# A change to a kernel

A Trainium2 kernel in Tile for eight cores. Each change is traced through the code before it is run; then its result is given, and at the end why.

## The inputs

From the reference program:

~~~python
D_MODEL = 1024
BATCH = 1
SEQ = 1024
DEPTH = 1
MEM_LEN = 256
HEAD_DIM = 64
N_DIFF_HEADS = 4
DIFF_V_DIM = 2 * HEAD_DIM
N_FOX_HEADS = 8
N_MEM_HEADS = 4
MEM_HEAD_DIM = D_MODEL // N_MEM_HEADS
D_FF = 4 * D_MODEL
N_BUCKETS = 32
MAX_DISTANCE = 128
Q_BLOCK = 128
EPS = 1e-6
DIFF_QK_W = N_DIFF_HEADS * 2 * HEAD_DIM
DIFF_V_W = N_DIFF_HEADS * DIFF_V_DIM
FOX_W = N_FOX_HEADS * HEAD_DIM
IN_SPLITS = [DIFF_QK_W, DIFF_QK_W, DIFF_V_W, FOX_W, FOX_W, FOX_W, N_FOX_HEADS, D_MODEL, D_MODEL]
IN_COLS = int(sum(IN_SPLITS))
IN_OFFSETS = [int(v) for v in np.cumsum(IN_SPLITS)[:-1]]
kernel_name = "hybrid_diff_fox_gated_block"
_drawn_inputs = setup_float32
def setup_float32(seed: int = 0) -> dict:
    key = jax.random.key(0)
    ks = jax.random.split(key, 24)
    n = lambda k, shape, s: jax.random.normal(k, shape, jnp.float32) * s
    gain = lambda k, shape: 1.0 + 0.02 * jax.random.normal(k, shape, jnp.float32)
    L = DEPTH
    return {
        "x": n(ks[0], (BATCH, SEQ, D_MODEL), 1.0),
        "mem": n(ks[1], (BATCH, MEM_LEN, D_MODEL), 1.0),
        "w_in": n(ks[2], (L, D_MODEL, IN_COLS), D_MODEL ** -0.5),
        "b_forget": 3.0 + n(ks[3], (L, N_FOX_HEADS), 1.0),
        "lambda_q1": n(ks[4], (L, HEAD_DIM), 0.1),
        "lambda_k1": n(ks[5], (L, HEAD_DIM), 0.1),
        "lambda_q2": n(ks[6], (L, HEAD_DIM), 0.1),
        "lambda_k2": n(ks[7], (L, HEAD_DIM), 0.1),
        "g_subln": gain(ks[8], (L, DIFF_V_DIM)),
        "rel_bias": n(ks[9], (N_BUCKETS, N_DIFF_HEADS), 0.5),
        "w_diff_out": n(ks[10], (L, DIFF_V_W, D_MODEL), DIFF_V_W ** -0.5),
        "w_fox_out": n(ks[11], (L, FOX_W, D_MODEL), FOX_W ** -0.5),
        "w_o": n(ks[12], (L, D_MODEL, D_MODEL), D_MODEL ** -0.5),
        "g_mix": gain(ks[13], (L, D_MODEL)),
        "g_mem_q": gain(ks[14], (L, D_MODEL)),
        "g_mem_kv": gain(ks[15], (L, D_MODEL)),
        "w_q_mem": n(ks[16], (L, D_MODEL, D_MODEL), D_MODEL ** -0.5),
        "w_kv_mem": n(ks[17], (L, D_MODEL, 2 * D_MODEL), D_MODEL ** -0.5),
        "w_o_mem": n(ks[18], (L, D_MODEL, D_MODEL), D_MODEL ** -0.5),
        "g_mlp": gain(ks[19], (L, D_MODEL)),
        "w1": n(ks[20], (L, D_MODEL, D_FF), D_MODEL ** -0.5),
        "w2": n(ks[21], (L, D_FF, D_MODEL), D_FF ** -0.5),
        "g_final": gain(ks[22], (D_MODEL,)),
    }
def setup_float32(seed=0):
    import zlib
    import numpy as np
    out = dict(_drawn_inputs(seed))
    spreads = {}
    factors = {'lambda_k1': 4.16,
     'lambda_q2': 4.423,
     'g_subln': 6.323,
     'g_mix': 3.188,
     'g_mem_q': 8.0,
     'g_mem_kv': 8.0,
     'g_mlp': 9.74,
     'g_final': 7.952}
    for name, (base, spread) in spreads.items():
        noise = np.random.default_rng([zlib.crc32(name.encode()), seed]).standard_normal(out[name].shape)
        drawn = base * np.exp(spread * noise) if base else spread * noise
        out[name] = __import__('jax').numpy.asarray(drawn.astype(out[name].dtype))
    for name, factor in factors.items():
        out[name] = (out[name] * factor).astype(out[name].dtype)
    return out
def setup_inputs():
    return {k: jnp.asarray(v).astype(jnp.bfloat16) for k, v in setup_float32(0).items()}
~~~

## The kernel

This version passes the check below. Parts that the changes do not touch are left out, as marked.

~~~python
import math
import numpy as np
import ml_dtypes
import concourse.bass as bass
import concourse.tile as tile
from concourse import mybir
from concourse.kernels.custom_comms.operand import DstId, remote_transfer
from concourse.libnrt import PhysicalAddress, get_dma_mask_from_physical, logical_to_physical_core_id
BF = mybir.dt.bfloat16
F32 = mybir.dt.float32
R32 = mybir.dt.float32r
F16 = mybir.dt.float16
AF = mybir.ActivationFunctionType
OP = mybir.AluOpType
AX = mybir.AxisListType
P = 128
D = 1024
NB = 8
EPS = 1e-6
BIG = 1e30
LAMBDA_INIT = 0.8 - 0.6
GROUPS = [list(range(8))]
ARMS = 256
def input_shard_spec():
    return {
        "rel_bias": (None, ("core_a", "core_b")),
        "b_forget": (None, ("core_a", "core_b", "hbm")),
    }
def _bf(a):
    return np.ascontiguousarray(a.astype(ml_dtypes.bfloat16))
def _buckets(dist):
    dist = np.maximum(dist, 0)
    d = np.maximum(dist, 1).astype(np.float32)
    large = 16 + (np.log(d / np.float32(16)) / np.float32(np.log(128 / 16)) * np.float32(16)).astype(np.int32)
    large = np.minimum(large, 31)
    return np.where(dist < 16, dist, large)
# ... lines 37 to 63 left out
def kernel(tc, ins, outs):
# ... lines 65 to 70 left out
    gscr = nc.dram_tensor("gscr", [1, 384], BF, kind="Internal")
    x = ins["x"][0]
    mem = ins["mem"][0]
    w_in = ins["w_in"][0]
    const = tc.alloc_tile_pool(name="const", bufs=1)
    wpool = tc.alloc_tile_pool(name="wpool", bufs=9)
    psum = tc.alloc_tile_pool(name="psum", bufs=1, space=bass.MemoryType.PSUM)
    turn = {"n": 0, "split": False}
    def bank(cols, dt, name, scores):
        if not turn["split"]:
            scores = turn["n"] % 4 != 3
            turn["n"] += 1
        return psum.tile([P, cols], dt, tag="s" if scores else "o", bufs=6 if scores else 2, name=name)
    def ps(name, scores=False):
        return bank(512, F32, name, scores)
    def psb(name, dt=F16):
        return bank(1024, dt, name, False)
    early = tc.alloc_tile_pool(name="early", bufs=1)
    gmx = const.tile([8, P], BF, name="gmx")
    nc.scalar.dma_start(out=gmx[:], in_=ins["g_mix"][0].rearrange("(k p) -> k p", p=P))
    ohs = const.tile([33, 384], BF, name="ohs")
    nc.scalar.dma_start(out=ohs[:], in_=oh_d[:, :])
    tabs = const.tile([33, 1], BF, name="tabs")
    nc.vector.memset(tabs[:], 1.0)
    nc.scalar.dma_start(out=tabs[0:32, :], in_=ins["rel_bias"][:, :])
    idt = const.tile([P, P], BF, name="idt")
    nc.scalar.dma_start(out=idt[:], in_=cb_d[:, 0:P])
    identb = idt[:]
    xts = [early.tile([P, D], BF, tag="xt", bufs=5, name="xt") for b in range(NB)]
    def load_x(b):
        nc.sync.dma_start(out=xts[b][:], in_=x[b * P:(b + 1) * P, :])
    wb = early.tile([P, NB, 449], BF, tag="wbt", name="wb")
    def wcols(c0, c1, off):
        nc.sync.dma_start(out=wb[:, :, c0:c1], in_=w_in[:, off].rearrange("(k p) c -> p k c", p=P))
    load_x(0)
# ... lines 106 to 120 left out
    QT = early.tile([P, D], R32, name="QT")
    KT = early.tile([P, D], R32, name="KT")
    Vall = early.tile([P, NB, 3, 65], F16, name="Vall")
    zf = early.tile([P, NB], F32, name="zf")
    rx = early.tile([P, NB], F32, name="rx")
    sx = early.tile([P, NB], F32, name="sx")
    nc.vector.memset(Vall[:, :, :, 64:65], 1.0)
    rcs = early.tile([P, P], BF, name="rcs")
    nc.vector.memset(rcs[:], 0.0)
    cs = early.tile([P, P], BF, name="cs")
    nc.vector.memset(cs[:], 0.0)
    CT = early.tile([P, P], BF, name="CT")
    nmax = early.tile([P, 2, NB], F32, name="nmax")
    mpart = early.tile([P, 2, NB, 2], F32, name="mpart")
    logf = early.tile([P, NB], F32, name="logf")
    incl = early.tile([P, NB], F32, name="incl")
    ones8 = early.tile([P, NB], F32, name="ones8")
    nc.vector.memset(ones8[:], 1.0)
    osend = const.tile([P, NB, 192], F16, name="osend")
    orecv = const.tile([P, NB, 192], F16, name="orecv")
    xTs = [None, None]
    order = {}
    lo, hi = slice(0, 64), slice(64, 128)
    bfor = const.tile([P, 1], BF, name="bfor")
    nc.gpsimd.dma_start(out=bfor[:], in_=ins["b_forget"][0:1, :].broadcast_to((P, 1)))
    cb = const.tile([P, cb_np.shape[1]], BF, name="cb")
    nc.sync.dma_start(out=cb[:], in_=cb_d[:, :])
    cf = const.tile([P, 2 * P], F32, name="cf")
    nc.sync.dma_start(out=cf[:], in_=cf_d[:, :])
    gin = const.tile([25, P], BF, name="gin")
    for i, nm in enumerate(("g_mem_q", "g_mem_kv", "g_mlp")):
        nc.gpsimd.dma_start(out=gin[8 * i:8 * i + 8, :], in_=ins[nm][0].rearrange("(k p) -> k p", p=P))
    nc.gpsimd.dma_start(out=gin[24:25, :], in_=ins["g_subln"][:, :])
    lqk = const.tile([P, 4, 64], BF, name="lqk")
    for i, nm in enumerate(("lambda_q1", "lambda_k1", "lambda_q2", "lambda_k2")):
        nc.gpsimd.dma_start(out=lqk[:, i, :], in_=ins[nm][0:1, :].broadcast_to((P, 64)))
    gfin = const.tile([P, D], BF, name="gfin")
    ident = const.tile([P, P], F16, name="ident")
# ... lines 159 to 162 left out
    xown = const.tile([P, D], BF, name="xown")
    nc.sync.dma_start(out=xown[:], in_=x[bass.ds(pid * P, P), :])
    mts = []
    for b in range(2):
        mt = early.tile([P, D], BF, tag="xt", bufs=5, name="mt")
        nc.sync.dma_start(out=mt[:], in_=mem[b * P:(b + 1) * P, :])
        mts.append(mt)
    nc.sync.dma_start(out=gfin[:], in_=ins["g_final"].rearrange("(o d) -> o d", o=1).broadcast_to((P, D)))
    wkv = early.tile([P, NB, 256], BF, name="wkv")
    w_kv = ins["w_kv_mem"][0]
    nc.sync.dma_start(out=wkv[:, :, 0:128], in_=w_kv[:, bass.ds(pid * P, P)].rearrange("(k p) c -> p k c", p=P))
    nc.sync.dma_start(out=wkv[:, :, 128:256], in_=w_kv[:, bass.ds(pid * P + 1024, P)].rearrange("(k p) c -> p k c", p=P))
    def wchunk(src, r0, nk, c0, ncol, name):
        t = wpool.tile([P, nk, ncol], BF, tag="w", name=name)
        h = nk // 2
        for i in range(2):
            r = r0 + i * h * P
            d = nc.sync.dma_start(
                out=t[:, i * h:(i + 1) * h, :], in_=src[r:r + h * P, c0:c0 + ncol].rearrange("(k p) c -> p k c", p=P))
            if len(wdmas) >= 3:
                tc.add_manual_dep(
                    d.ins, wdmas[-3].ins.name, mybir.DependencyInfo(mybir.DependencyClass.Sync, mybir.DependencyReason.DATA),
                    reason="few weight loads in flight")
            wdmas.append(d)
        return t
    wdmas = []
    wg = [wchunk(w_in, 0, 8, 3080 + 512 * i, 512, "wg") for i in range(4)]
    wfox = wchunk(ins["w_fox_out"][0], 0, 4, 0, 1024, "wfox")
    wdif = wchunk(ins["w_diff_out"][0], 0, 4, 0, 1024, "wdif")
    wo = [wchunk(ins["w_o"][0], 512 * i, 4, 0, 1024, "wo") for i in range(2)]
    wq = [wchunk(ins["w_q_mem"][0], 512 * i, 4, 0, 1024, "wq") for i in range(2)]
    wom = [wchunk(ins["w_o_mem"][0], 512 * i, 4, 0, 1024, "wom") for i in range(2)]
    w1 = [wchunk(ins["w1"][0], 0, 8, 512 * i, 512, "w1") for i in range(8)]
    w2 = [wchunk(ins["w2"][0], 1024 * (i % 4), 8, 512 * (i // 4), 512, "w2") for i in range(8)]
    mm = nc.tensor.matmul
    nhalf = const.tile([P, 1], F32, name="nhalf")
    nc.gpsimd.memset(nhalf[:], -0.5)
    epst = const.tile([P, 1], F32, name="epst")
    nc.gpsimd.memset(epst[:], EPS)
    gps = psb("gps", BF)
    nc.tensor.transpose(gps[:, 0:8], gmx[:, :], identb[0:8, 0:8])
    gcm = const.tile([P, 8], F32, name="gcm")
    nc.vector.tensor_scalar(gcm[:], gps[:, 0:8], 32.0, None, op0=OP.mult)
    g_mix = gcm[:]
    wv = early.tile([P, NB, 193], F16, name="wv")
    wqk = early.tile([P, NB, 256], R32, name="wqk")
    def gain(dst, c0, c1, eng):
        eng.tensor_tensor(dst, wb[:, :, c0:c1], g_mix.unsqueeze(2).broadcast_to((P, 8, c1 - c0)), op=OP.mult)
    def after(op, dep, why):
        tc.add_manual_dep(op.ins, dep.ins.name, mybir.DependencyInfo(mybir.DependencyClass.Sync, mybir.DependencyReason.DATA), reason=why)
        return op
    def row_sumsq(src, ss):
        junk = early.tile([P, D], BF, tag="junk", bufs=1, name="junk")
        nc.scalar.activation(junk[:], src[:], AF.Square, accum_out=ss)
    def rstd_of(ss, rs, n):
        ms = early.tile([P, n], F32, tag="ms", bufs=3, name="ms")
        nc.vector.tensor_scalar(ms[:], ss, D * EPS, None, op0=OP.add)
        nc.gpsimd.tensor_tensor(rs, ms[:], nhalf[:].broadcast_to((P, n)), op=OP.pow)
    def rms_rows(src):
        ss = early.tile([P, 1], F32, tag="ss", bufs=3, name="ss")
        rs = early.tile([P, 1], F32, tag="rs", bufs=3, name="rs")
        row_sumsq(src, ss[:])
        nc.gpsimd.tensor_scalar(ss[:], ss[:], D * EPS, None, op0=OP.add)
        nc.gpsimd.tensor_tensor(rs[:], ss[:], nhalf[:], op=OP.pow)
        xn = early.tile([P, D], F16, tag="xn", bufs=3, name="xn")
        order["xn"] = nc.gpsimd.tensor_scalar(xn[:], src[:], rs[:], None, op0=OP.mult)
        return xn
    def transp8(src, name, dt=F16):
        t = psb(name, dt)
        for k in range(8):
            nc.tensor.transpose(t[:, k * P:(k + 1) * P], src[:, k * P:(k + 1) * P], identb if dt == BF else ident)
        return t
    def bcast(g):
        return g.unsqueeze(2).broadcast_to((P, 8, P))
    def split2(dst, src, shape, nm):
        nc.vector.tensor_copy(dst(0), src)
        nc.vector.tensor_tensor(dst(1), src, dst(0), op=OP.subtract)
    bf32 = early.tile([P, 1], F32, name="bf32")
    nc.vector.tensor_copy(bf32[:], bfor[:])
    def xT_block(b):
        hb = b // 4
        if b % 4 == 0:
            xTs[hb] = early.tile([P, NB, 512], R32, tag="big", bufs=2, name="xT")
        tp = transp8(xts[b], "tp", BF)
        dst = xTs[hb][:, :, (b % 4) * P:(b % 4 + 1) * P]
        src = tp[:].rearrange("p (k t) -> p k t", k=8)
        if b in (1, 4):
            nc.scalar.activation(dst, src, AF.Copy)
        else:
            nc.vector.tensor_copy(dst, src)
        row_sumsq(xts[b], sx[:, b:b + 1])
    v_acc = {}
    def v_mm(b):
        lc = slice((b % 4) * P, (b % 4 + 1) * P)
        v_acc[b] = acc = ps("v")
        n = 193 if b < 4 else 192
        for k in range(8):
            mm(acc[:, 0:n], lhsT=xTs[b // 4][:, k, lc].bitcast(BF)[:, 1::2], rhs=wv[:, k, 0:n], start=(k == 0), stop=(k == 7))
    def z_late():
        acc = ps("zl")
        for b in range(4):
            for k in range(8):
                mm(acc[:, b:b + 1], lhsT=xTs[1][:, k, b * P:(b + 1) * P].bitcast(BF)[:, 1::2], rhs=wv[:, k, 192:193], start=(k == 0), stop=(k == 7))
        zt = early.tile([P, 4], F32, name="zt")
        nc.vector.tensor_tensor(zt[:], acc[:, 0:4], rx[:, 4:8], op=OP.mult)
        nc.vector.tensor_scalar(zf[:, 4:8], zt[:], bf32[:], None, op0=OP.add)
    def v_evac(b):
        nc.scalar.activation(
            Vall[:, b, :, 0:64], v_acc[b][:, 0:192].rearrange("p (g d) -> p g d", g=3), AF.Copy, scale=rx[:, b:b + 1])
        if b < 4:
            nc.vector.tensor_scalar(zf[:, b:b + 1], v_acc[b][:, 192:193], rx[:, b:b + 1], bf32[:], op0=OP.mult, op1=OP.add)
    qk_acc = {}
    def qk_mm(hb, t):
        for w0 in ((128, 0)[t],):
            acc = ps("qk", scores=(hb == 1 and t == 1))
            qk_acc[hb, t] = acc
            for k in range(8):
                mm(acc[:], lhsT=wqk[:, k, w0:w0 + 128], rhs=xTs[hb][:, k, :], start=(k == 0), stop=(k == 7))
    rbc = early.tile([P, 2, 512], F32, name="rbc")
    def r_rows():
        split2(lambda j: rcs[:, 8 * j:8 * j + 8], rx[:], [8], "spr")
        rtp = ps("rtp")
        mm(rtp[:, 0:P], lhsT=rcs[:], rhs=identb, start=True, stop=True)
        RT = early.tile([P, P], BF, name="RT")
        order["RT"] = nc.vector.tensor_copy(RT[:], rtp[:, 0:P])
        return RT
    rbps = {}
    def r_bcast(RT, hb):
        rbps[hb] = rbp = ps("rbp")
        for b in range(4):
            mm(rbp[:, b * P:(b + 1) * P], lhsT=sel[0:64, 4 * hb + b, :], rhs=RT[0:64, :], start=True, stop=True)
        nc.scalar.activation(rbc[:, hb, :], rbp[:], AF.Copy)
    def qk_evac(hb):
        c = slice(512 * hb, 512 * hb + 512)
        for (dst, t) in ((KT, 0), (QT, 1)):
            order["qk"] = nc.vector.tensor_tensor(dst[:, c], qk_acc[hb, t][:], rbc[:, hb, :], op=OP.mult)
    def forget():
        za = early.tile([P, NB], F32, name="za")
        nc.scalar.activation(za[:], zf[:], AF.Abs)
        ze = early.tile([P, NB], F32, name="ze")
        nc.scalar.activation(ze[:], za[:], AF.Exp, scale=-1.0)
        zl = early.tile([P, NB], F32, name="zl")
        nc.scalar.activation(zl[:], ze[:], AF.Ln, bias=1.0)
        after(nc.vector.scalar_tensor_tensor(logf[:], zf[:], 0.0, zl[:], op0=OP.min, op1=OP.subtract), order["RT"], "no wait before it")
    def cumul_mm():
        cps = ps("cps")
        mm(cps[:, 0:8], lhsT=cf[:, 0:P], rhs=logf[:], start=True, stop=True)
        mm(cps[:, 8:16], lhsT=cf[:, P:2 * P], rhs=logf[:], start=True, stop=True)
        tot = early.tile([P, NB], F32, name="tot")
        after(nc.vector.tensor_copy(tot[:], cps[:, 8:16]), order["qk"], "behind the queries")
        nc.vector.tensor_tensor_scan(incl[:], ones8[:], tot[:], 0.0, op0=OP.mult, op1=OP.add)
        excl = early.tile([P, NB], F32, name="excl")
        nc.vector.tensor_tensor(excl[:], tot[:], incl[:], op=OP.subtract)
        c8 = early.tile([P, NB], F32, name="c8")
        nc.vector.tensor_tensor(c8[:], excl[:], cps[:, 0:8], op=OP.subtract)
        split2(lambda j: cs[:, 64 + 8 * j:64 + 8 * j + 8], c8[:], [8], "spc")
        c8r = early.tile([P, NB], F32, name="c8r")
        nc.vector.tensor_tensor(c8r[:], c8[:], cs[:, 64:72], op=OP.subtract)
        order["cs"] = nc.vector.tensor_tensor(cs[:, 80:88], c8r[:], cs[:, 72:80], op=OP.subtract)
    def cumul_T():
        ctp = ps("ctp")
        mm(ctp[:, 0:P], lhsT=cs[:], rhs=identb, start=True, stop=True)
        nc.scalar.activation(CT[:], ctp[:, 0:P], AF.Copy)
    sbank, ploc, tloc, slots = {}, {}, {}, {"n": 0}
    def scores(units):
        seqs, views = [], []
        for hd in "df":
            t = ps("s" + hd, scores=True)
            rows = lo if hd == "d" else hi
            ops, off = [], 0
            for i, part in units:
                qs = slice(i * P, (i + 1) * P)
                k0 = part * 512
                k1 = min((i + 1) * P, k0 + 512)
                w = k1 - k0
                o = off - k0
                ops.append((off, off + w, QT[rows, qs], KT[rows, k0:k1]))
                if hd == "d":
                    for kb, hc in ((i - 1, 128), (i, 0)):
                        if k0 <= kb * P < k1:
                            for h in range(2):
                                ops.append((o + kb * P, o + kb * P + P, hank[:, h, hc:hc + P], half[lo, h, :]))
                else:
                    if k1 == (i + 1) * P:
                        for h in range(2):
                            ops.append((off + w - P, off + w, half[hi, 2 + h, :], half[hi, h, :]))
                    for kb in range(k0 // P, k1 // P):
                        ops.append((o + kb * P, o + kb * P + P, sel[hi, kb, :], CT[hi, :]))
                views.append((i, part, hd, t[:, off:off + w]))
                sbank.setdefault((i, hd), []).append((t[:, off:off + w], k0, w))
                off += w
            seqs.append((t, ops))
        for n in range(max(len(ops) for _, ops in seqs)):
            for t, ops in seqs:
                if n < len(ops):
                    mm(t[:, ops[n][0]:ops[n][1]], lhsT=ops[n][2], rhs=ops[n][3], start=(n == 0), stop=(n == len(ops) - 1))
        for i, part, hd, v in views:
            u = "df".index(hd)
            nc.vector.tensor_reduce(mpart[:, u, i, part:part + 1], v, axis=AX.X, op=OP.max)
        if units[0][0] < 4:
            iu = slice(units[0][0], units[-1][0] + 1, 2)
            nc.vector.tensor_scalar(nmax[:, :, iu], mpart[:, :, iu, 0], -0.125, None, op0=OP.mult)
        for i, part, hd, v in views:
            u = "df".index(hd)
            if part == 1:
                nc.vector.tensor_scalar(
                    nmax[:, u, i:i + 1], mpart[:, u, i, 0:1], mpart[:, u, i, 1:2], -0.125, op0=OP.max, op1=OP.mult)
    def probs(blocks):
        if "t" not in slots:
            slots["t"] = early.tile([P, 8, D], F16, tag="big", bufs=2, name="PP")
        for i in blocks:
            for u in range(2):
                slot, off = (2 * u + i // 2, 512 * (i % 2)) if i < 4 else (2 * (i % 2) + u, 0)
                ploc[i, "df"[u]] = slots["t"][:, slot, off:off + (i + 1) * P]
        for part in range(2):
            for i in blocks:
                for u in range(2):
                    for v, k0, w in sbank[i, "df"[u]][part:part + 1]:
                        nc.scalar.activation(ploc[i, "df"[u]][:, k0:k0 + w], v, AF.Exp, scale=0.125, bias=nmax[:, u, i:i + 1])
    def probs_T(blocks, hd):
        t = psb("pT")
        slot = 4 + slots["n"] % 4
        slots["n"] += 1
        dst = slots["t"][:, slot, :]
        n = 0
        for i in blocks:
            for h in hd:
                tloc[i, h] = dst[:, n * P:(n + i + 1) * P]
                for j in range(i + 1):
                    nc.tensor.transpose(t[:, n * P:(n + 1) * P], ploc[i, h][:, j * P:(j + 1) * P], ident)
                    n += 1
        nc.vector.tensor_copy(dst[:, 0:n * P], t[:, 0:n * P])
    def pv(blocks):
        o = ps("o")
        nb = len(blocks)
        seq = []
        for n, i in enumerate(blocks):
            for j in range(i + 1):
                seq.append((195 * n, 195 * n + 130, tloc[i, "d"][:, j * P:(j + 1) * P], Vall[:, j, 0:2, :].rearrange("p a b -> p (a b)"), j == 0, j == i))
            for j in range(i + 1):
                seq.append((195 * n + 130, 195 * n + 195, tloc[i, "f"][:, j * P:(j + 1) * P], Vall[:, j, 2, :], j == 0, j == i))
        for c0, c1, l, r, a, b in seq:
            mm(o[:, c0:c1], lhsT=l, rhs=r, start=a, stop=b)
        o3 = o[:, 0:195 * nb].rearrange("p (g d) -> p g d", g=3 * nb)
        rc = early.tile([P, 6, 1], F32, tag="rc", bufs=2, name="rc")
# ... lines 408 to 411 left out
    with tc.manual_schedule(engines={mybir.EngineType.PE, mybir.EngineType.Activation}):
# ... lines 413 to 415 left out
        grow = const.tile([1, 384], BF, name="grow")
        nc.vector.tensor_copy(grow[:], vps[0:1, 0:384])
        nc.gpsimd.dma_start(out=gscr[:, :], in_=grow[:])
        hank = const.tile([64, 2, 256], BF, name="hank")
# ... lines 420 to 431 left out
        gcol = const.tile([P, 25], F32, name="gcol")
        nc.vector.tensor_copy(gcol[:], gps[:, 0:25])
        gkv32 = const.tile([P, 8], F32, name="gkv32")
# ... lines 435 to 438 left out
        lpr = const.tile([P, 2, 64], F32, name="lpr")
        nc.vector.tensor_tensor(lpr[:], lqk[:, 0::2, :], lqk[:, 1::2, :], op=OP.mult)
        lsum = const.tile([P, 2], F32, name="lsum")
        nc.vector.tensor_reduce(lsum[:], lpr[:], axis=AX.X, op=OP.add)
        lex = const.tile([P, 2], F32, name="lex")
        nc.scalar.activation(lex[:], lsum[:], AF.Exp)
        nlam = const.tile([P, 1], F32, name="nlam")
        nc.vector.scalar_tensor_tensor(nlam[:], lex[:, 1:2], -LAMBDA_INIT, lex[:, 0:1], op0=OP.add, op1=OP.subtract)
        gsub8 = const.tile([P, 1], F32, name="gsub8")
        nc.vector.tensor_scalar(gsub8[:], g_sub, (1.0 - LAMBDA_INIT) * math.sqrt(128.0), None, op0=OP.mult)
        hTo = const.tile([P, NB, P], F16, name="hTo")
        xTo = const.tile([P, NB, P], BF, name="xTo")
# ... lines 451 to 470 left out
        RT = r_rows()
# ... lines 472 to 475 left out
        junk1 = early.tile([P, 1], F32, name="junk1")
        nc.scalar.activation(junk1[:], epst[:], AF.Exp)
        qk_evac(0)
        cumul_mm()
        r_bcast(RT, 1)
        tp = transp8(xown, "tpx", BF)
        after(nc.vector.tensor_copy(xTo[:], tp[:].rearrange("p (k t) -> p k t", k=8)), order["cs"], "behind the running sums")
        v_mm(5)
        v_evac(5)
        tph = transp8(xn_own, "tpo")
        v_mm(6)
        cumul_T()
        nc.scalar.activation(hTo[:], tph[:].rearrange("p (k t) -> p k t", k=8), AF.Copy)
        hgain = nc.gpsimd.tensor_tensor(hTo[:], hTo[:], bcast(g_mix), op=OP.mult)
        v_evac(6)
        turn["split"] = True
        scores([(0, 0), (2, 0)])
        scores([(1, 0)])
        scores([(3, 0)])
        xn_mem = [rms_rows(mts[b]) for b in range(2)]
        qk_mm(1, 0)
        probs([0, 2])
        probs([1])
        probs([3])
        qk_mm(1, 1)
        qk_evac(1)
        v_mm(7)
        v_evac(7)
        sig = const.tile([P, 2, NB, P], F16, name="sig")
        def gate(n, fs=range(4), acc=None, scores=False):
            acc = acc or ps("gate", scores)
            for f in fs:
                for k in range(8):
                    mm(acc[:, f * P:(f + 1) * P], lhsT=wg[n][:, k, f * P:(f + 1) * P], rhs=hTo[:, k, :], start=(k == 0), stop=(k == 7))
            return acc
        def gate_evac(n, acc):
            gi, hf = n // 2, n % 2
            th = const.tile([P, 512], F32, tag="ge", bufs=1, name="ge")
            nc.scalar.activation(th[:], acc[:], AF.Tanh, scale=0.5)
            nc.gpsimd.tensor_scalar(
                sig[:, gi, 4 * hf:4 * hf + 4, :].rearrange("p f t -> p (f t)"), th[:], 0.5, 0.5, op0=OP.mult, op1=OP.add)
        memT = early.tile([P, NB, 256], F16, name="memT")
        wkg = early.tile([P, NB, 256], F16, tag="wbt", name="wkg")
        after(nc.gpsimd.tensor_tensor(wkg[:], wkv[:], g_kv.unsqueeze(2).broadcast_to((P, 8, 256)), op=OP.mult), order["xn"], "behind the short ones")
        probs_T([0, 1], "df")
        probs_T([2], "df")
        probs_T([3], "df")
        scores([(4, 0)])
        scores([(4, 1)])
# ... lines 525 to 528 left out
        for i in range(5, 8):
# ... lines 530 to 535 left out
            if i == 5:
                for b in range(2):
                    tp = transp8(xn_mem[b], "tpm")
                    if b:
                        nc.scalar.activation(memT[:, :, b * P:(b + 1) * P], tp[:].rearrange("p (k t) -> p k t", k=8), AF.Copy)
                    else:
                        nc.vector.tensor_copy(memT[:, :, b * P:(b + 1) * P], tp[:].rearrange("p (k t) -> p k t", k=8))
            if i == 6:
                kvmine = const.tile([P, 512], F16, name="kvmine")
                kvall = const.tile([P, 8, 512], F16, name="kvall")
                acc = ps("kacc")
                for k in range(8):
                    mm(acc[:, 0:256], lhsT=wkg[:, k, 0:128], rhs=memT[:, k, :], start=(k == 0), stop=(k == 7))
                nc.vector.tensor_copy(kvmine[:, 0:256], acc[:, 0:256])
                acc = ps("vacc")
                for b in range(2):
                    for k in range(8):
                        mm(acc[:, b * P:(b + 1) * P], lhsT=memT[:, k, b * P:(b + 1) * P], rhs=wkg[:, k, 128:256], start=(k == 0), stop=(k == 7))
                nc.vector.tensor_copy(kvmine[:, 256:512], acc[:, 0:256])
            if i == 7:
                g0 = gate(0, scores=True)
            pv([i - 1])
        for hd in "df":
            probs_T([7], hd)
        gate_evac(0, g0)
        g1 = gate(1, range(2), scores=True)
        pv([7])
        after(nc.gpsimd.tensor_scalar(gfin[:], gfin[:], 32.0, None, op0=OP.mult), order["xn"], "behind the short ones")
        turn["split"] = False
        gate(1, range(2, 4), g1)
        gate_evac(1, g1)
        g2 = gate(2)
    with tc.collective(replica_groups=GROUPS, shared_outs=[kvall[:], orecv[:]], sems=2) as cc:
        inc = cc.remote_dma_broadcast_einops(kvall[:], kvmine[:], remote_sem=cc.sems[0], repeat="R p f -> S p R f")
        inc2 = cc.remote_dma_broadcast_einops(orecv[:], osend[:], remote_sem=cc.sems[1], rearrange="R p S f -> S p R f")
        cc.wait_inc(cc.sems[1], inc2, acquire=[orecv[:]])
        cc.wait_inc(cc.sems[0], inc, acquire=[kvall[:]])
    early.release()
    late = tc.alloc_tile_pool(name="late", bufs=1, reuse_waits="tile")
    def rstd_late(dst, ss, d, n):
        ms = late.tile([P, n], F32, tag="msl", bufs=2, name="msl")
        nc.vector.tensor_scalar(ms[:], ss, d * EPS, None, op0=OP.add)
        nc.gpsimd.tensor_tensor(dst, ms[:], nhalf[:].broadcast_to((P, n)), op=OP.pow)
    ones = late.tile([P, 1], BF, name="ones")
    nc.gpsimd.memset(ones[:], 1.0)
    near = late.tile([P, 3, D], BF, name="near")
    far = late.tile([P, 4, D], BF, name="far")
    ybT = late.tile([P, 4, P], F16, name="ybT")
    yaT = late.tile([P, 4, P], F16, name="yaT")
    mT = late.tile([P, NB, P], F16, name="mT")
    def proj_T(w, rhs, name, between=None):
        banks = [ps(name), ps(name)]
        for kh in range(2):
            if kh and between:
                between()
            for hf in range(2):
                for f in range(4):
                    c = (4 * hf + f) * P
                    for k in range(4):
                        mm(banks[hf][:, f * P:(f + 1) * P], lhsT=w[kh][:, k, c:c + P], rhs=rhs[:, 4 * kh + k, :],
                           start=(kh == 0 and f == 0 and k == 0), stop=(kh == 1 and f == 3 and k == 3))
        return banks
    def resid(banks, prev, g, nm, dt):
        xT = late.tile([P, NB, P], F32, tag=nm + "x", name=nm + "x")
        xg = late.tile([P, NB, P], dt, tag="xg", name=nm + "g")
        xs = late.tile([P, NB, P], BF, tag="xs", name=nm + "s")
        for hf in range(2):
            sl = slice(4 * hf, 4 * hf + 4)
            nc.vector.tensor_tensor(xT[:, sl, :], banks[hf][:].rearrange("p (f t) -> p f t", f=4), prev[:, sl, :], op=OP.add)
            nc.vector.tensor_tensor(xg[:, sl, :], xT[:, sl, :], g[:, sl].unsqueeze(2).broadcast_to((P, 4, P)), op=OP.mult)
            nc.scalar.activation(xs[:, sl, :], xT[:, sl, :], AF.Square)
        return xT, xg, xs
    def sumsq(xs, nm):
        sp = ps(nm)
        for k in range(8):
            mm(sp[:, 0:1], lhsT=xs[:, k, :], rhs=ones[:], start=(k == 0), stop=(k == 7))
        return sp
    with tc.manual_schedule(engines={mybir.EngineType.PE, mybir.EngineType.Activation}):
        dd = late.tile([P, 4, P], F32, name="dd")
        nc.vector.scalar_tensor_tensor(dd[:], orecv[:, 1::2, 0:128], nlam[:], orecv[:, 0::2, 0:128], op0=OP.mult, op1=OP.add)
        sq = late.tile([P, 4, P], F32, name="sq")
        s4 = late.tile([P, 4], F32, name="s4")
        nc.vector.tensor_tensor(sq[:], dd[:], dd[:], op=OP.mult)
        nc.vector.tensor_reduce(s4[:], sq[:], axis=AX.X, op=OP.add)
        r4 = late.tile([P, 4], F32, name="r4")
        rstd_late(r4[:], s4[:], 128, 4)
        tp = psb("ybt")
        yb = late.tile([P, NB, 64], F16, name="yb")
        nc.scalar.activation(yb[:], orecv[:, :, 128:192], AF.Copy)
        for k in range(4):
            nc.tensor.transpose(tp[:, k * P:(k + 1) * P], yb[:, 2 * k:2 * k + 2, :].rearrange("p a b -> p (a b)"), ident)
        nc.scalar.activation(ybT[:].rearrange("p k t -> p (k t)"), tp[:, 0:512], AF.Copy)
        gate_evac(2, g2)
        gate_evac(3, gate(3))
        ya = late.tile([P, 4, P], F16, name="ya")
        nc.vector.tensor_tensor(ya[:], dd[:], r4[:].unsqueeze(2).broadcast_to((P, 4, P)), op=OP.mult)
        def branch(w, rhs, hf, name):
            acc = ps(name)
            for f in range(4):
                for k in range(4):
                    mm(acc[:, f * P:(f + 1) * P], lhsT=w[:, k, (4 * hf + f) * P:(4 * hf + f + 1) * P], rhs=rhs[:, k, :], start=(k == 0), stop=(k == 3))
            return acc
        mbs = []
        for hf in range(2):
            bps = branch(wfox, ybT, hf, "bps")
            mb = late.tile([P, 512], F32, tag="mb", bufs=2, name="mb")
            nc.vector.tensor_tensor(mb[:], bps[:], sig[:, 1, 4 * hf:4 * hf + 4, :].rearrange("p f t -> p (f t)"), op=OP.mult)
            mbs.append(mb)
        tp = psb("yat")
        for k in range(4):
            nc.tensor.transpose(tp[:, k * P:(k + 1) * P], ya[:, k, :], ident)
        nc.scalar.activation(yaT[:].rearrange("p k t -> p (k t)"), tp[:, 0:512], AF.Copy, scale=gsub8[:])
        for hf in range(2):
            aps = branch(wdif, yaT, hf, "aps")
            ma = late.tile([P, 512], F32, tag="ma", bufs=2, name="ma")
            nc.vector.tensor_tensor(ma[:], aps[:], sig[:, 0, 4 * hf:4 * hf + 4, :].rearrange("p f t -> p (f t)"), op=OP.mult)
            nc.vector.tensor_tensor(mT[:, 4 * hf:4 * hf + 4, :].rearrange("p f t -> p (f t)"), ma[:], mbs[hf][:], op=OP.add)
        x1, x1g, x1s = resid(proj_T(wo, mT, "wo_"), xTo, g_mq, "x1", F16)
        rs1 = late.tile([P, 1], F32, name="rs1")
        nrs1 = late.tile([P, 1], F32, name="nrs1")
        def norm1():
            sp = sumsq(x1s, "ss1")
            rstd_late(rs1[:], sp[:, 0:1], D, 1)
            nc.vector.tensor_scalar(rs1[:], rs1[:], 2.0, None, op0=OP.mult)
            nc.vector.tensor_scalar(nrs1[:], rs1[:], -1.0, None, op0=OP.mult)
        qbk = proj_T(wq, x1g, "q_", norm1)
        qT = late.tile([P, NB, P], F16, tag="qT", name="qT")
        pm = late.tile([P, 4, 256], F16, name="pm")
        mx4 = late.tile([P, 4], F32, name="mx4")
        nb4 = late.tile([P, 4], F32, name="nb4")
        sm4 = late.tile([P, 4], F32, name="sm4")
        rc4 = late.tile([P, 4], F32, name="rc4")
        pT = late.tile([P, 8, P], F16, name="pT")
        oT = late.tile([P, NB, P], F16, tag="mT", name="oT")
# ... lines 670 to 708 left out
        aT = late.tile([P, 32, P], BF, name="aT")
        def up(c, acc, kh):
            for f in range(4):
                for k in range(4 * kh, 4 * kh + 4):
                    mm(acc[:, f * P:(f + 1) * P], lhsT=w1[c][:, k, f * P:(f + 1) * P], rhs=x2g[:, k, :],
                       start=(kh == 0 and f == 0 and k == 0), stop=(kh == 1 and f == 3 and k == 7))
        def relu2(c, acc):
            rl = late.tile([P, 512], BF, tag="rl", bufs=2, name="rl")
            nc.scalar.activation(rl[:], acc[:], AF.Relu)
            return nc.vector.tensor_tensor(aT[:, 4 * c:4 * c + 4, :].rearrange("p f t -> p (f t)"), rl[:], rl[:], op=OP.mult)
# ... lines 719 to 724 left out
        for c in range(2, 8):
            acc = ps("u")
            up(c, acc, 0)
            up(c, acc, 1)
            last = relu2(c, acc)
            if c < 4:
                ms = nc.gpsimd.memset((near, far)[c - 2][:], 0.0)
                tc.add_manual_dep(
                    ms.ins, last.ins.name, mybir.DependencyInfo(mybir.DependencyClass.Sync, mybir.DependencyReason.DATA),
                    reason="the queue is free from here")
        sp2 = sumsq(x2s, "ss2")
        ms2 = late.tile([P, 1], F32, name="ms2")
        nc.vector.tensor_scalar(ms2[:], sp2[:, 0:1], 1.0 / D, EPS, op0=OP.mult, op1=OP.add)
        rs2 = late.tile([P, 1], F32, name="rs2")
        nc.vector.reciprocal(rs2[:], ms2[:])
        x2b = late.tile([P, NB, P], BF, tag="qT", name="x2b")
        nc.vector.tensor_copy(x2b[:], x2[:])
        tp = psb("x2r", BF)
        for k in range(8):
            nc.tensor.transpose(tp[:, k * P:(k + 1) * P], x2b[:, k, :], identb)
        x2r = late.tile([P, D], BF, tag="sq", name="x2r")
        nc.vector.tensor_copy(x2r[:], tp[:])
        sqw = late.tile([P, 1], F32, name="sqw")
        nc.scalar.activation(sqw[:], epst[:], AF.Sqrt)
        yT = late.tile([P, NB, P], BF, tag="xg", name="yT")
        y = late.tile([P, D], F32, tag="x1x", name="y")
        yg = late.tile([P, D], F32, tag="x2x", name="yg")
        groups = ((0, 4), (4, 7), (7, 8))
        ssy = late.tile([P, len(groups)], F32, name="ssy")
        sb = late.tile([P, 1], F32, name="sb")
        sy = late.tile([P, 1], F32, name="sy")
        ry = late.tile([P, 1], F32, name="ry")
        junk = late.tile([P, D], BF, tag="dd", name="junkl")
        mine = late.tile([P, D], BF, name="mine")
        for h in range(2):
            t = slice(64 * h, 64 * h + 64)
            for g, (f0, f1) in enumerate(groups):
                n = f1 - f0
                yp = ps("y")
                for k in range(32):
                    for f in range(f0, f1):
                        w = w2[4 * (f // 4) + k // 8]
                        mm(yp[:, (f - f0) * 64:(f - f0 + 1) * 64], lhsT=w[:, k % 8, f % 4 * P:(f % 4 + 1) * P], rhs=aT[:, k, t],
                           start=(k == 0 and f == f0), stop=(k == 31 and f == f1 - 1))
                nc.vector.tensor_copy(yT[:, f0:f1, t], yp[:, 0:64 * n].rearrange("p (f t) -> p f t", f=n))
                tp = psb("yt", BF)
                for f in range(f0, f1):
                    nc.tensor.transpose(tp[0:64 * h + 64, (f - f0) * P:(f - f0 + 1) * P], yT[:, f, 0:64 * h + 64], identb)
                c = slice(f0 * P, f1 * P)
                nc.vector.scalar_tensor_tensor(y[t, c], tp[t, 0:n * P], rs2[t], x2r[t, c], op0=OP.mult, op1=OP.add)
                nc.scalar.activation(junk[t, c], y[t, c], AF.Square, accum_out=ssy[t, g:g + 1])
                nc.vector.tensor_tensor(yg[t, c], y[t, c], gfin[t, c], op=OP.mult)
                if g == 1:
                    nc.vector.scalar_tensor_tensor(sb[t], ssy[t, 0:1], D * EPS, ssy[t, 1:2], op0=OP.add, op1=OP.add)
            nc.scalar.activation(sy[t], ssy[t, 2:3], AF.Sqrt, bias=sb[t])
            nc.vector.reciprocal(ry[t], sy[t])
            nc.vector.tensor_scalar(mine[t, 0:640], yg[t, 0:640], ry[t], None, op0=OP.mult)
            nc.scalar.activation(mine[t, 640:D], yg[t, 640:D], AF.Copy, scale=ry[t])
    halves = (slice(0, 64), slice(64, P))
    with tc.collective(replica_groups=GROUPS, shared_outs=[near[:], far[:]], sems=4) as cc:
        for arm in tc.SwitchCoreId([mybir.EngineType.Pool], n=ARMS):
            rank = arm.logical % 8
            src = int(arm) % 128
            dst = logical_to_physical_core_id(arm.logical % 128 - rank, arm.node_id_4, trn_type="TRN2")
            if rank:
                to = PhysicalAddress.from_phys(dst, node_id=arm.node_id_4)
                for h, t in enumerate(halves):
                    cc.remote_dma_fused([remote_transfer(
                        dst_ids=[DstId(rid=to.rid, pnc=to.pnc)],
                        dma_engine_mask=get_dma_mask_from_physical(src, dst),
                        remote_sem=cc.sems[2 * h + rank // 4].sem,
                        src=mine[t, :],
                        dst=near[t, rank - 1, :] if rank < 4 else far[t, rank - 4, :],
                    )])
            else:
                cc.wait_entry_barrier(synchronizes=[near[:], far[:]])
                n_in = [0, 0]
                for r in range(1, 8):
                    other = logical_to_physical_core_id(arm.logical % 128 + r, arm.node_id_4, trn_type="TRN2")
                    n_in[r // 4] += bin(get_dma_mask_from_physical(other, src)).count("1")
                for h, t in enumerate(halves):
                    cc.wait_inc(cc.sems[2 * h], n_in[0], acquire=[near[t]])
                    cc.wait_inc(cc.sems[2 * h + 1], n_in[1], acquire=[far[t]])
    for t in halves:
        a, b = t.start, t.stop
        rows = out[0].rearrange("(r p) f -> p r f", p=P)
        nc.sync.dma_start(out=rows[a:b, 0, :], in_=mine[t, :])
        nc.sync.dma_start(out=rows[a:b, 1:4, :], in_=near[t, :, :])
        nc.sync.dma_start(out=rows[a:b, 4:8, :], in_=far[t, :, :])
    late.release()
    psum.release()
    wpool.release()
    const.release()
~~~

## The check

Each version is built for the chip and then run in the instruction-level simulator with its race detector on. The run must end, and the outputs must be finite and agree with the reference within bounds. A version can fail by a data race, a semaphore race, a deadlock, NaN or inf, wrong values, a read of memory that it has not written, or a refusal by the build. The simulator fills memory that was never written with NaN and refuses most reads of bytes that still belong to an earlier tile. Tile gives a tile its slot at its first write; tiles of one tag take their slots in the order in which the code first writes them, while other ready work may be reordered; a deadlock over slots is found when the kernel is built.

## Change 1, to the kernel above

~~~diff
--- before.py
+++ after.py
@@ -172,8 +172,8 @@
     w_kv = ins["w_kv_mem"][0]
     nc.sync.dma_start(out=wkv[:, :, 0:128], in_=w_kv[:, bass.ds(pid * P, P)].rearrange("(k p) c -> p k c", p=P))
     nc.sync.dma_start(out=wkv[:, :, 128:256], in_=w_kv[:, bass.ds(pid * P + 1024, P)].rearrange("(k p) c -> p k c", p=P))
-    def wchunk(src, r0, nk, c0, ncol, name):
-        t = wpool.tile([P, nk, ncol], BF, tag="w", name=name)
+    wdmas = []
+    def wload(t, src, r0, nk, c0, ncol):
         h = nk // 2
         for i in range(2):
             r = r0 + i * h * P
@@ -185,15 +185,22 @@
                     reason="few weight loads in flight")
             wdmas.append(d)
         return t
-    wdmas = []
-    wg = [wchunk(w_in, 0, 8, 3080 + 512 * i, 512, "wg") for i in range(4)]
+    def wchunk(src, r0, nk, c0, ncol, name, pool=None):
+        if pool is None:
+            t = wpool.tile([P, nk, ncol], BF, tag="w", name=name)
+        else:
+            t = pool.tile([P, nk, ncol], BF, tag="wl", bufs=3, name=name)
+        return wload(t, src, r0, nk, c0, ncol)
+    wg = [wchunk(w_in, 0, 8, 3080 + 512 * i, 512, "wg") for i in range(2)]
     wfox = wchunk(ins["w_fox_out"][0], 0, 4, 0, 1024, "wfox")
     wdif = wchunk(ins["w_diff_out"][0], 0, 4, 0, 1024, "wdif")
-    wo = [wchunk(ins["w_o"][0], 512 * i, 4, 0, 1024, "wo") for i in range(2)]
-    wq = [wchunk(ins["w_q_mem"][0], 512 * i, 4, 0, 1024, "wq") for i in range(2)]
-    wom = [wchunk(ins["w_o_mem"][0], 512 * i, 4, 0, 1024, "wom") for i in range(2)]
-    w1 = [wchunk(ins["w1"][0], 0, 8, 512 * i, 512, "w1") for i in range(8)]
-    w2 = [wchunk(ins["w2"][0], 1024 * (i % 4), 8, 512 * (i // 4), 512, "w2") for i in range(8)]
+    def more_weights():
+        big = early.tile([P, 2, NB, 512], BF, tag="big", bufs=2, name="wg23")
+        wg.extend(wload(big[:, i], w_in, 0, 8, 3080 + 512 * (2 + i), 512) for i in range(2))
+        wo.extend(wchunk(ins["w_o"][0], 512 * i, 4, 0, 1024, "wo") for i in range(2))
+        wq.extend(wchunk(ins["w_q_mem"][0], 512 * i, 4, 0, 1024, "wq") for i in range(2))
+        wom.extend(wchunk(ins["w_o_mem"][0], 512 * i, 4, 0, 1024, "wom") for i in range(2))
+    wo, wq, wom = [], [], []
     mm = nc.tensor.matmul
     nhalf = const.tile([P, 1], F32, name="nhalf")
     nc.gpsimd.memset(nhalf[:], -0.5)
@@ -368,8 +375,6 @@
                 nc.vector.tensor_scalar(
                     nmax[:, u, i:i + 1], mpart[:, u, i, 0:1], mpart[:, u, i, 1:2], -0.125, op0=OP.max, op1=OP.mult)
     def probs(blocks):
-        if "t" not in slots:
-            slots["t"] = early.tile([P, 8, D], F16, tag="big", bufs=2, name="PP")
         for i in blocks:
             for u in range(2):
                 slot, off = (2 * u + i // 2, 512 * (i % 2)) if i < 4 else (2 * (i % 2) + u, 0)
@@ -489,6 +494,8 @@
         hgain = nc.gpsimd.tensor_tensor(hTo[:], hTo[:], bcast(g_mix), op=OP.mult)
         v_evac(6)
         turn["split"] = True
+        slots["t"] = early.tile([P, 8, D], F16, tag="big", bufs=2, name="PP")
+        more_weights()
         scores([(0, 0), (2, 0)])
         scores([(1, 0)])
         scores([(3, 0)])
@@ -572,6 +579,8 @@
         cc.wait_inc(cc.sems[0], inc, acquire=[kvall[:]])
     early.release()
     late = tc.alloc_tile_pool(name="late", bufs=1, reuse_waits="tile")
+    w1 = [wchunk(ins["w1"][0], 0, 8, 512 * i, 512, "w1", late if i in (1, 2, 4) else None) for i in range(8)]
+    w2 = [wchunk(ins["w2"][0], 1024 * (i % 4), 8, 512 * (i // 4), 512, "w2", late if i in (0, 3, 6) else None) for i in range(8)]
     def rstd_late(dst, ss, d, n):
         ms = late.tile([P, n], F32, tag="msl", bufs=2, name="msl")
         nc.vector.tensor_scalar(ms[:], ss, d * EPS, None, op0=OP.add)
@@ -749,13 +758,21 @@
         yT = late.tile([P, NB, P], BF, tag="xg", name="yT")
         y = late.tile([P, D], F32, tag="x1x", name="y")
         yg = late.tile([P, D], F32, tag="x2x", name="yg")
-        groups = ((0, 4), (4, 7), (7, 8))
-        ssy = late.tile([P, len(groups)], F32, name="ssy")
+        groups = ((4, 7), (7, 8))
+        ssy = late.tile([P, 3], F32, name="ssy")
         sb = late.tile([P, 1], F32, name="sb")
         sy = late.tile([P, 1], F32, name="sy")
         ry = late.tile([P, 1], F32, name="ry")
         junk = late.tile([P, D], BF, tag="dd", name="junkl")
         mine = late.tile([P, D], BF, name="mine")
+        def y_rows(t, c, acc, g):
+            nc.vector.scalar_tensor_tensor(y[t, c], acc, rs2[t], x2r[t, c], op0=OP.mult, op1=OP.add)
+            nc.scalar.activation(junk[t, c], y[t, c], AF.Square, accum_out=ssy[t, g:g + 1])
+            nc.vector.tensor_tensor(yg[t, c], y[t, c], gfin[t, c], op=OP.mult)
+        yp = ps("y")
+        for k in range(32):
+            mm(yp[:], lhsT=aT[:, k, :], rhs=w2[k // 8][:, k % 8, :], start=(k == 0), stop=(k == 31))
+        y_rows(slice(0, P), slice(0, 512), yp[:], 0)
         for h in range(2):
             t = slice(64 * h, 64 * h + 64)
             for g, (f0, f1) in enumerate(groups):
@@ -763,18 +780,14 @@
                 yp = ps("y")
                 for k in range(32):
                     for f in range(f0, f1):
-                        w = w2[4 * (f // 4) + k // 8]
-                        mm(yp[:, (f - f0) * 64:(f - f0 + 1) * 64], lhsT=w[:, k % 8, f % 4 * P:(f % 4 + 1) * P], rhs=aT[:, k, t],
+                        mm(yp[:, (f - f0) * 64:(f - f0 + 1) * 64], lhsT=w2[4 + k // 8][:, k % 8, f % 4 * P:(f % 4 + 1) * P], rhs=aT[:, k, t],
                            start=(k == 0 and f == f0), stop=(k == 31 and f == f1 - 1))
                 nc.vector.tensor_copy(yT[:, f0:f1, t], yp[:, 0:64 * n].rearrange("p (f t) -> p f t", f=n))
                 tp = psb("yt", BF)
                 for f in range(f0, f1):
                     nc.tensor.transpose(tp[0:64 * h + 64, (f - f0) * P:(f - f0 + 1) * P], yT[:, f, 0:64 * h + 64], identb)
-                c = slice(f0 * P, f1 * P)
-                nc.vector.scalar_tensor_tensor(y[t, c], tp[t, 0:n * P], rs2[t], x2r[t, c], op0=OP.mult, op1=OP.add)
-                nc.scalar.activation(junk[t, c], y[t, c], AF.Square, accum_out=ssy[t, g:g + 1])
-                nc.vector.tensor_tensor(yg[t, c], y[t, c], gfin[t, c], op=OP.mult)
-                if g == 1:
+                y_rows(t, slice(f0 * P, f1 * P), tp[t, 0:n * P], g + 1)
+                if g == 0:
                     nc.vector.scalar_tensor_tensor(sb[t], ssy[t, 0:1], D * EPS, ssy[t, 1:2], op0=OP.add, op1=OP.add)
             nc.scalar.activation(sy[t], ssy[t, 2:3], AF.Sqrt, bias=sb[t])
             nc.vector.reciprocal(ry[t], sy[t])
@@ -805,12 +818,15 @@
                 for h, t in enumerate(halves):
                     cc.wait_inc(cc.sems[2 * h], n_in[0], acquire=[near[t]])
                     cc.wait_inc(cc.sems[2 * h + 1], n_in[1], acquire=[far[t]])
+    rows = out[0].rearrange("(r p) f -> p r f", p=P)
+    st = None
     for t in halves:
-        a, b = t.start, t.stop
-        rows = out[0].rearrange("(r p) f -> p r f", p=P)
-        nc.sync.dma_start(out=rows[a:b, 0, :], in_=mine[t, :])
-        nc.sync.dma_start(out=rows[a:b, 1:4, :], in_=near[t, :, :])
-        nc.sync.dma_start(out=rows[a:b, 4:8, :], in_=far[t, :, :])
+        for r0, r1, src in ((0, 1, mine[t, :]), (1, 4, near[t, :, :]), (4, 8, far[t, :, :])):
+            dst = rows[t, r0, :] if r0 == 0 else rows[t, r0:r1, :]
+            d = nc.sync.dma_start(out=dst, in_=src)
+            if st is not None and r0 == 0:
+                after(d, st, "stores in the order of arrival")
+            st = d
     late.release()
     psum.release()
     wpool.release()
~~~

### Trace

1. The diff, hunk by hunk.
 - `wchunk` splits into `wload` and `wchunk`. `wdmas` moves up. An optional pool brings tag "wl", bufs 3.
 - `wg` keeps two eager tiles. `more_weights()` makes `wg23` `[P, 2, NB, 512]` BF in `early`, tag "big", bufs 2, and loads wo, wq and wom.
 - `probs` no longer makes `PP` (tag "big"). It is made after `turn["split"] = True`, followed by `more_weights()`.
 - `w1` and `w2` load after `late` is made, three of each into "wl".
 - The final product takes columns 0:512 as one full-row matmul group. `groups` loses (0, 4), and `y_rows` is new.
 - The stores become a loop with `after` between the halves.

2. `wload` and operands. `wload(big[:, i], ...)` receives a `[P, 8, 512]` view. With nk = 8, h = 4, the two DMAs write `t[:, 0:4, :]` and `t[:, 4:8, :]`, each 512 columns wide, from rows 0 and 512. Columns 3080 + 1024 = 4104 and 4616 are those the old `wg[2]` and `wg[3]` had. `wo, wq, wom = [], [], []` is bound before the call, and `extend` fills them. The shapes close.

3. wpool slots, 9 of them. Write order is wg0, wg1, wfox, wdif, wo0, wo1, wq0, wq1, wom0, which makes 9; wom1 is the tenth. It needs wg0's release, whose last reader is `g0 = gate(0, scores=True)` at i == 7. Only wom1 itself and later loads chained by `wdmas[-3]` stand behind it, and gate 0 reads none of those. In the late part, w1[0] needs the next free slot, wg1's, after gate 1. No loop shows here.

4. The "big" tag. Its tiles are:
 - `xTs[0]`: `[P, 8, 512]` R32, 8·512·4 = 16384 bytes, first written by `xT_block(0)`.
 - `xTs[1]`: the same size, first written by `xT_block(4)`.
 - `PP`: 8·1024·2 = 16384 bytes.
 - `wg23`: 2·8·512·2 = 16384 bytes.
 There are two slots. The old code had three tiles, and `PP` took whichever slot came free first, that of `xTs[0]`. Now there are four. Which of the two new ones comes first?

5. The `tile()` calls stand in the order `PP`, `wg23`. A slot, however, is given at the first write. `PP` is first written in `probs([0, 2])` by `nc.scalar.activation(ploc[i, "df"[u]][:, k0:k0 + w], v, AF.Exp, ...)`. `wg23` is first written by the `nc.sync.dma_start` inside `more_weights()`. In code order `more_weights()` comes before `scores([(0, 0), (2, 0)])`, and `probs([0, 2])` comes after three `scores` calls and `qk_mm(1, 0)`. So the write order within "big" is xTs[0], xTs[1], wg23, PP. Moving the `tile()` call of `PP` up does not change that.

6. Which slots follow? `xTs[0]` is read by `v_mm(0..3)` and `qk_mm(0, ·)`. `qk_evac(0)` consumes the latter before the split, so this slot comes free first and `wg23` takes it. `PP` is left with the slot of `xTs[1]`. The printed readers of `xTs[1]` are `v_mm(5)`, `v_mm(6)`, `qk_mm(1, 0)` with `rhs=xTs[hb][:, k, :]`, `qk_mm(1, 1)` and `v_mm(7)`. The last three stand after the split. Other readers, `z_late` and `v_mm(4)`, fall in lines left out and are not needed here. So the first Exp of `probs([0, 2])` must wait for `qk_mm(1, 0)`, `qk_mm(1, 1)` and `v_mm(7)`. The other slot cannot serve it: `wg23` holds that until gate 2 and gate 3 have read it, which is later still.

7. Can `qk_mm(1, 1)` run before `probs([0, 2])`? Its bank comes from `ps("qk", scores=(hb == 1 and t == 1))`, and with `split` True this is tag "s", bufs 6. By hand after the split:
 - `scores([(0, 0), (2, 0)])`: "sd" and "sf", s tiles 1 and 2.
 - `scores([(1, 0)])`: 3 and 4.
 - `scores([(3, 0)])`: 5 and 6.
 - `qk_mm(1, 0)`: t = 0, tag "o".
 - `qk_mm(1, 1)`: s tile 7.
 All six "s" slots are held by score tiles, so tile 7 needs one of them released.

8. When is a score tile released? Its readers are the `tensor_reduce` into `mpart` and the Exp in `probs`, which reads `v` from `sbank[i, "df"[u]]`. Tiles 1 and 2 hold blocks 0 and 2, tiles 3 and 4 block 1, tiles 5 and 6 block 3. Every one of the six is last read by an Exp that writes into `PP`. The DVE reductions alone release none of them.

9. The loop then reads: the first Exp waits for the slot of `xTs[1]`; that slot waits for `qk_mm(1, 1)`; `qk_mm(1, 1)` waits for an "s" bank; every "s" bank waits for an Exp into `PP`. Could reordering escape? The section is under `tc.manual_schedule` for PE and Activation, so those two keep code order. Even free order could not help, since each edge is a slot or data dependency. Before the change `PP` had the slot of `xTs[0]`, so the Exps ran, freed the "s" banks, and `qk_mm(1, 1)` followed. The change breaks exactly that.

10. A second place is `wg[3]`, now `big[:, 1]` in `early`. `gate_evac(3, gate(3))` reads it after `early.release()` and after `late` is made. Does a late tile overlay it? The addresses cannot be formed from the printed lines. If the release waits for all accessors, an overlaid `yb` or `dd` would wait on gate 3, while PE does the transposes of `yb` before gate 3: another possible circle. If it does not wait, gate 3 could read overwritten bytes. This stays possible rather than certain.

11. The final product. `w2[k // 8]` for k = 0..31 picks w2[0..3], which are columns 0:512 at rows 1024·(k // 8). `lhsT=aT[:, k, :]` is `[128, 128]` and the output is `[128 tokens, 512]` fp32, one bank. `start` falls only at k = 0. `y_rows(slice(0, P), slice(0, 512), yp[:], 0)` writes `ssy[:, 0:1]`. The loop then has g = 0 for (4, 7), giving `ssy[t, 1:2]`, and g = 1 for (7, 8), giving `ssy[t, 2:3]`. `sb` at g == 0 sums columns 0 and 1, and the Sqrt takes column 2. Each tensor op has at most one PSUM input. The values close.

12. The "wl" tiles are w1[1], w1[2], w1[4], w2[0], w2[3], w2[6] over three slots. Each w2 tile waits for the `up` of a w1 tile, and that comes earlier on PE. The stores: the later half's row-0 DMA waits on the previous half's far store, and no wait runs the other way. Both close.

13. Ranking. The circle of step 9 rests on the write order within "big" and the six "s" banks, all in printed lines, and holds on every schedule. It is met when the kernel is built, before any run that could show step 10. The forecast is a deadlock over slots between `PP`, `xTs[1]` and the score banks.

Verdict before the run: it deadlocks (chance of passing: 6 in 100).

### Result

The version deadlocked.

~~~text
concourse.bass_interp.DeadlockException: Deadlock detected!
Tile qk_670 (needed by I-671, InstMatmult from kernel.py::287) is waiting for a slot of tag 's' of pool 'psum' (bufs=6); all of that tag's slots are held by sd_580, sd_605, sd_620, sf_581, sf_606, sf_621.
Tile PP_556 (needed by I-662, InstActivation from kernel.py::386) is waiting for a slot of tag 'big' of pool 'early' (bufs=2); all of that tag's slots are held by wg23_557, xT_296.
Tile wom_577 (needed by I-578, InstDMACopy from kernel.py::180) is waiting for a slot of tag 'w' of pool 'wpool' (bufs=9); all of that tag's slots are held by wdif_199, wfox_196, wg_190, wg_193, wo_562, wo_565, wom_574, wq_568, wq_571.
If the tiles on a line above must be live at the same time, raise bufs= for their tag or give some of them another tag.
Core 0, ins I-663, InstActivation from kernel.py::386 deadlocked waiting for instruction I-662, InstActivation from kernel.py::386 to start in instruction I-663
Core 0, ins I-664, InstActivation from kernel.py::386 deadlocked waiting for instruction I-663, InstActivation from kernel.py::386 to start in instruction I-664
Core 0, ins I-672, InstMatmult from kernel.py::287 deadlocked waiting for instruction I-671, InstMatm
~~~

## Trying a fix

Step 9 found this circle: `qk_670` lacks an "s" bank, `PP_556` a "big" slot held by `wg23_557` and `xT_296`. `PP` must be written before `wg23`. Step 10's read of `wg23` after `early.release()` is mended too. `wom_577` merely awaits gate 0. The message is cut.

~~~diff
--- before.py
+++ after.py
@@ -496,5 +496,4 @@
         turn["split"] = True
         slots["t"] = early.tile([P, 8, D], F16, tag="big", bufs=2, name="PP")
-        more_weights()
         scores([(0, 0), (2, 0)])
         scores([(1, 0)])
@@ -509,4 +508,5 @@
         v_mm(7)
         v_evac(7)
+        more_weights()
         sig = const.tile([P, 2, NB, P], F16, name="sig")
         def gate(n, fs=range(4), acc=None, scores=False):
@@ -573,4 +573,5 @@
         gate_evac(1, g1)
         g2 = gate(2)
+        g3 = gate(3)
     with tc.collective(replica_groups=GROUPS, shared_outs=[kvall[:], orecv[:]], sems=2) as cc:
         inc = cc.remote_dma_broadcast_einops(kvall[:], kvmine[:], remote_sem=cc.sems[0], repeat="R p f -> S p R f")
@@ -636,5 +637,5 @@
         nc.scalar.activation(ybT[:].rearrange("p k t -> p (k t)"), tp[:, 0:512], AF.Copy)
         gate_evac(2, g2)
-        gate_evac(3, gate(3))
+        gate_evac(3, g3)
         ya = late.tile([P, 4, P], F16, name="ya")
         nc.vector.tensor_tensor(ya[:], dd[:], r4[:].unsqueeze(2).broadcast_to((P, 4, P)), op=OP.mult)
~~~

The Exps now write `PP` first, into the slot of `xTs[0]`, and free the "s" banks; `wg23` follows `v_mm(7)`. Gate 3 reads `wg23` before `early` is released. The new risk is banks: `g2`, `g3` and `ybt` are live together, but three consecutive turns use at most one "o" bank of two. The space of `late` with three "wl" tiles remains the main doubt. Chance of passing: 77 in 100.

The patched version passed the check.

The run passed, so the circle is gone, and the three "wl" tiles in `late` fit. It does not prove the `g3` hunk alone, and the patched version was not run on a chip. The patch cures the fault for the check. It gives up the early issue of `more_weights()`, so the loads of wo, wq and wom now follow `v_evac(7)` in the code too, and the place of gate 3 behind the collective.

## Why change 1 failed

The rule is from the checker's statement and decides the case: a tile gets its slot at its first write, and tiles of one tag are first written in code order. Before the change no `wg23` existed, and `PP` was the third and last tile of tag "big", so no load could take the slot that the Exps needed.

On a chip. The build stops while the instructions are being ordered, so no program exists and nothing reaches a chip.

The trace in hindsight. Steps 5 to 9 decided it. Recounted: 16384 bytes for each tile of tag "big", nine weight tiles before `wom_577`, six score tiles.

The result settles that `wg23` held one "big" slot when `PP` asked for its own, though the calls that read `xTs[0]` are left out. Step 3's wait of the tenth weight tile is real and closed no loop by itself. Step 10 rests on addresses not printed, and its doubt about `gate(3)` reading `wg23` after `early.release()` stays unsettled, since the first run ended in the deadlock. The patched version does not have that read: `g3 = gate(3)` stands before the collective.

To carry over. When the first write of a tile in a tag with few slots is moved or added, order that tag's tiles by first write rather than by `tile()` call, and follow what the tile left with the last slot must wait for, including banks held by the instructions that would write it.
